# A change to a kernel

A Trainium2 kernel in raw Bass. Each change is traced through the code before it is run; then its result is given, and at the end why.

## The inputs

From the reference program:

~~~python
D_MODEL = 1024
BATCH = 1
SEQ = 1024
DEPTH = 1
DEC_BATCH = 8
DEC_SEQ = 16
PAST_LEN = 256
CHUNK = 64
RET_HEADS = 8
RET_DK = 64
RET_DV = 64
ATT_HEADS = 8
ATT_KV_HEADS = 2
ATT_HD = 64
IDX_HEADS = 8
IDX_DIM = 64
TOPK_MAX = 256
N_BUCKETS = 32
MAX_DISTANCE = 128
D_FF = 4 * D_MODEL
Q_BLOCK = 128
ROPE_BASE = 10000.0
EPS = 1e-6
RET_W = RET_HEADS * RET_DV
ATT_W = ATT_HEADS * ATT_HD
MIX_W = RET_W + ATT_W
SPLIT_SIZES = [RET_HEADS * RET_DK, RET_HEADS * RET_DK, RET_W, RET_W,
               ATT_W, ATT_KV_HEADS * ATT_HD, ATT_KV_HEADS * ATT_HD,
               IDX_HEADS * IDX_DIM, IDX_DIM, IDX_HEADS]
D_IN = sum(SPLIT_SIZES)
SPLIT_OFFSETS = [int(o) for o in np.cumsum(SPLIT_SIZES)[:-1]]
kernel_name = "hybrid_retention_dsa_stream_step"
_drawn_inputs = setup_inputs
def setup_inputs(seed: int = 0) -> dict:
    key = jax.random.key(seed)
    ks = jax.random.split(key, 16)
    nrm = lambda k, shape, s: jax.random.normal(k, shape, jnp.float32) * s
    return {
        "x_prompt": nrm(ks[0], (BATCH, SEQ, D_MODEL), 1.0),
        "x_sample": nrm(ks[1], (DEC_BATCH, DEC_SEQ, D_MODEL), 1.0),
        "state_ret": nrm(ks[2], (DEPTH, DEC_BATCH, RET_HEADS, RET_DK, RET_DV), 1.0),
        "cache_k": nrm(ks[3], (DEPTH, DEC_BATCH, PAST_LEN, ATT_KV_HEADS, ATT_HD), 1.0),
        "cache_v": nrm(ks[4], (DEPTH, DEC_BATCH, PAST_LEN, ATT_KV_HEADS, ATT_HD), 1.0),
        "cache_kidx": nrm(ks[5], (DEPTH, DEC_BATCH, PAST_LEN, IDX_DIM), 1.0),
        "w_in": nrm(ks[6], (DEPTH, D_MODEL, D_IN), D_MODEL ** -0.5),
        "w_out": nrm(ks[7], (DEPTH, MIX_W, D_MODEL), MIX_W ** -0.5),
        "w_up": nrm(ks[8], (DEPTH, D_MODEL, D_FF), D_MODEL ** -0.5),
        "w_down": nrm(ks[9], (DEPTH, D_FF, D_MODEL), D_FF ** -0.5),
        "g_pre_mix": 1.0 + nrm(ks[10], (DEPTH, D_MODEL), 0.05),
        "g_post_mix": 1.0 + nrm(ks[11], (DEPTH, D_MODEL), 0.05),
        "g_pre_ffn": 1.0 + nrm(ks[12], (DEPTH, D_MODEL), 0.05),
        "g_post_ffn": 1.0 + nrm(ks[13], (DEPTH, D_MODEL), 0.05),
        "rel_bias": nrm(ks[14], (N_BUCKETS, ATT_HEADS), 0.5),
    }
def setup_inputs(seed=0):
    import zlib
    import numpy as np
    out = dict(_drawn_inputs(seed))
    spreads = {}
    factors = {}
    for name, (base, spread) in spreads.items():
        noise = np.random.default_rng([zlib.crc32(name.encode()), seed]).standard_normal(out[name].shape)
        drawn = base * np.exp(spread * noise) if base else spread * noise
        out[name] = __import__('jax').numpy.asarray(drawn.astype(out[name].dtype))
    for name, factor in factors.items():
        out[name] = (out[name] * factor).astype(out[name].dtype)
    return out
~~~

## The kernel

This version passes the check below. Parts that the changes do not touch are left out, as marked.

~~~python
from collections import namedtuple
from contextlib import ExitStack
import concourse.bass as bass
from concourse import mybir
from concourse.alu_op_type import AluOpType as ALU
import numpy as np
ACT = mybir.ActivationFunctionType
AX = mybir.AxisListType
F32 = mybir.dt.float32
F32R = mybir.dt.float32r
I32 = mybir.dt.int32
F16 = mybir.dt.float16
BF16 = mybir.dt.bfloat16
P = 128
D = 1024
DC = D // P
SEQ, STREAMS, NEW, PAST = 1024, 8, 16, 256
PT = SEQ // P
TILES = PT + 1
TOK = TILES * P
HEADS, HD = 8, 64
PAIRS = HEADS // 2
KV = 2
CHUNK = 64
TOPK, TOPK_S = 256, (PAST + NEW) // 4
LS = PAST + NEW
BUCKETS, MAX_DIST = 32, 128
DFF = 4 * D
# ... lines 29 to 31 left out
GT = 384
# ... lines 33 to 36 left out
TOEP = 400
Z_COLS = 392
# ... lines 39 to 45 left out
def constants():
    f = np.float32
    c = {}
    c["ident"] = np.eye(P, dtype=f)
# ... lines 50 to 81 left out
    sp = np.zeros((P, 240))
# ... lines 83 to 110 left out
def hybrid_layer_kernel(nc, a, o):
    (y_p, y_s, st_p, ck_p, cv_p, ci_p, st_s, ck_s, cv_s, ci_s) = o
    x_p, x_s = a["x_prompt"][0], a["x_sample"].rearrange("b t d -> (b t) d")
# ... lines 114 to 121 left out
    def rows(p_dram, s_dram, t):
        return p_dram[t * P:(t + 1) * P] if t < PT else s_dram
    mix = nc.dram_tensor("mix_scratch", [TOK, D], F32, kind="Internal").ap()
    hres = nc.dram_tensor("h_scratch", [TOK, D], F32, kind="Internal").ap()
    aq_d = nc.dram_tensor("aq_scratch", [TOK, 4 * P], F32, kind="Internal").ap()
    iw_d = nc.dram_tensor("iw_scratch", [P, HEADS], F32, kind="Internal").ap()
    toep_d = nc.dram_tensor("toeplitz_scratch", [HEADS, NEW, TOEP + 1], F32, kind="Internal").ap()
    with ExitStack() as top:
        sems, sem_scope = {}, [top.enter_context(ExitStack())]
        def sem(name):
            if name not in sems:
                sems[name] = sem_scope[-1].enter_context(nc.semaphore(name))
            return sems[name]
        def alloc(ctx, name, shape, dt=F32):
            return ctx.enter_context(nc.sbuf_tensor(name, shape, dt))
        ident, half = alloc(top, "ident", [P, P]), alloc(top, "half", [P, 1])
        stage = alloc(top, "stage", [P, 2, D])
        under = [alloc(top, f"aT_{n}", [P, DC, SEQ], F32R) for n in ("hi", "lo")]
        phase_a = top.enter_context(ExitStack())
        first_key = lambda t: P * t * (t + 1) // 2
        scores = alloc(phase_a, "scores", [P, first_key(PT) + LS])
        score = [scores[:, first_key(t):first_key(t + 1)] for t in range(PT)] + [scores[:, first_key(PT):]]
        xs = scores[:, first_key(PT) - 4 * D:first_key(PT)].rearrange("p (b d) -> p b d", b=4)
        akT = alloc(phase_a, "akT", [P, P])
        spare, bias_s = alloc(phase_a, "spare", [P, 2048]), alloc(phase_a, "bias_s", [P, LS])
        ring_scope = phase_a.enter_context(ExitStack())
        aS = [alloc(ring_scope, f"aS_{n}", [P, DC, P], F32R) for n in ("hi", "lo")]
        ring = WeightRing(nc, ring_scope, sem, w_in, stage, spare)
        def a_tile(n, t):
            return under[n][:, :, t * P:(t + 1) * P] if t < PT else aS[n][:]
        kept = set(sems)
        sem_scope.append(ExitStack())
        index_block(nc, a, x_p, x_s, rows, sem, ident, a_tile, ring, akT, xs, score, iw_d, toep_d,
                    (ck_pf, cv_pf, ci_pf, ck_sf, cv_sf, ci_sf))
        index_scope = sem_scope.pop()
        index_sems = [n for n in sems if n not in kept]
        spent = sorted(sems[n].num for n in index_sems)
        assert len(spent) == spent[-1] - spent[0] + 1
        with ExitStack() as banks:
            bank = lambda name, n: banks.enter_context(nc.psum_tensor(name, [P, n], F32))
            wide = [bank(f"wide{i}", D) for i in range(2)]
            paired = [bank(f"paired{i}", D) for i in range(2)]
            narrow = [x[:, 512 * i:512 * (i + 1)] for x in paired for i in range(2)]
            with ExitStack() as ctx:
                retention, mask_out = retention_programs(nc, ctx, wide, narrow, a, sem, ident, a_tile, ring, score,
                                                         spare, mix, aq_d, st_p, st_s)
            ring_scope.close()
            with ExitStack() as ctx:
                attention, mT = attention_programs(
                    nc, ctx, wide, narrow, a, sem, ident, ring, mask_out, aq_d, akT, score, toep_d, spare, bias_s, mix,
                    ck_pf, cv_pf, cv_s, w_out, under, stage)
            phase_a.close()
# ... lines 174 to 176 left out
            nT = [alloc(top, f"nT_{n}", [P, DC, TOK], F32R) for n in ("hi", "lo")]
            raw_u = alloc(top, "raw_u", [P, DC, FB])
            with ExitStack() as ctx:
                output, wu0, last_tile = output_programs(nc, ctx, wide, narrow, a, x_p, x_s, rows, under, w_up, w_down, sem, ident,
                                              mix, hres, nT, raw_u, stage, mT, half)
            with ExitStack() as ctx:
                mlp = mlp_programs(nc, ctx, wide, paired, narrow, a, rows, w_up, w_down, sem, ident, nT, raw_u, stage,
# ... lines 184 to 225 left out
RING = 12
STREAM_START, STREAM_GAP = 2, 6
class WeightRing:
    def __init__(self, nc, ctx, sem, w_in, stage, spare):
# ... lines 230 to 244 left out
        ix_proj, rt_proj = sem("ix_proj"), sem("rt_proj")
        self.blocks = [dict(cols=Z_COLS, dmas=3, pieces=z_pieces, through=(ix_proj, TILES)),
                       dict(cols=512, dmas=1, pieces=plain_pieces(O_IQ), through=(ix_proj, TILES + PT - 1))]
        self.blocks += [dict(cols=512, dmas=2, pieces=retention_pieces(pr), through=(rt_proj, TILES * (pr + 1)))
# ... lines 249 to 253 left out
        self.hi = ctx.enter_context(nc.sbuf_tensor("w_hi", [P, RING, 512], F32R))
        self.lo = ctx.enter_context(nc.sbuf_tensor("w_lo", [P, RING, 512], F32R))
# ... lines 256 to 263 left out
    def wait_lo(self, eng, c):
        if c >= DC:
            eng.wait_ge(self.lo_done, c + 1 - DC // 2)
        else:
            eng.wait_ge(self.lo_dve if c % 2 else self.lo_done, c // 2 + 1)
    def load(self, sp, j):
        b, pair = self.blocks[j // (DC // 2)], j % (DC // 2)
        if j >= 4:
            before = j - 2 if j >= 6 else j - 4
            for c in (2 * before, 2 * before + 1):
                self.wait_lo(sp, c)
        for dst, src in b["pieces"](self.raw[self.slot(j)], pair):
            sp.dma_start(dst, src).then_inc(self.raw_in[self.slot(j)], 16)
    def _views(self, c):
        b = self.blocks[c // DC]
        raw = self.raw[self.slot(c // 2)][:, c % 2, 0:b["cols"]]
        hi, lo = self.hi[:, c % RING, 0:b["cols"]], self.lo[:, c % RING, 0:b["cols"]]
        if b.get("regroup"):
            raw = raw.rearrange("p (g m d) -> p g m d", g=KV, d=HD)
            hi = hi.rearrange("p (m g d) -> p g m d", g=KV, d=HD)
            lo = lo.rearrange("p (m g d) -> p g m d", g=KV, d=HD)
        return raw, hi, lo
    def split_hi(self, act, c):
        raw, hi, _ = self._views(c)
        act.wait_ge(self.raw_in[self.slot(c // 2)], self.arrived[c // 2])
        if c >= RING:
            b, d = divmod(c - RING, DC)
            if d < DC - 1:
                act.wait_ge(self.used, (DC - 1) * b + d + 1)
            else:
                act.wait_ge(*self.blocks[b]["through"])
        self.nc.scalar.activation(hi, raw, ACT.Copy).then_inc(self.hi_done, 1)
    def split_lo(self, pool, c):
        raw, hi, lo = self._views(c)
        pool.wait_ge(self.hi_done, c + 1)
        self.nc.gpsimd.tensor_tensor(lo, raw, hi.bitcast(F32), ALU.subtract).then_inc(self.lo_done, 1)
    def split_lo_dve(self, dve, c):
        raw, hi, lo = self._views(c)
        dve.wait_ge(self.hi_done, c + 1)
        self.nc.vector.tensor_tensor(lo, raw, hi.bitcast(F32), ALU.subtract).then_inc(self.lo_dve, 1)
def columns(w, c0, c1):
    return lambda pair: w[pair * 256:(pair + 1) * 256, c0:c1].rearrange("(k p) n -> p k n", k=2)
def three_products(nc, out, lhs, rhs, first, last):
    nc.tensor.matmul(out, lhs[0], rhs[0], start=first, stop=False)
    nc.tensor.matmul(out, lhs[0], rhs[1], start=False, stop=False)
    return nc.tensor.matmul(out, lhs[1], rhs[0], start=False, stop=last)
def split_points(first, units):
    plan = {u: [] for u in range(units)}
    for c in range(4):
        plan[first + c].append(c)
    plan[units - 1] += [4, 5, 6, 7]
    return plan
def index_block(nc, a, x_p, x_s, rows, sem, ident, a_tile, ring, akT, x, score, iw_d, toep_d, caches):
    ck_pf, cv_pf, ci_pf, ck_sf, cv_sf, ci_sf = caches
    QT = list(range(2, PT)) + [PT]
    NQ = len(QT)
    units_of = lambda t: [(t, h, c0, min(512, P * (t + 1) - c0)) for h in range(HEADS)
                          for c0 in range(0, P * (t + 1), 512)]
    units = [x for t in range(2, PT) for x in units_of(t)]
    NU = len(units)
    def group(n, c):
        if not 2 <= n < NQ + 1:
            return range(0)
# ... lines 327 to 329 left out
    with ExitStack() as ctx:
        sb = lambda n, s, dt=F32: ctx.enter_context(nc.sbuf_tensor(n, s, dt))
        with ExitStack() as early:
            eb = lambda n, s, dt=F32: early.enter_context(nc.sbuf_tensor(n, s, dt))
            xn, junk, gain = eb("n_xn", [P, 2, D]), eb("n_junk", [P, D]), eb("n_gain", [P, D])
# ... lines 335 to 338 left out
        toep, st = sb("toep", [HEADS, TOEP]), sb("n_st", [P, 4, TILES])
        ikT = [sb(f"ikT_{n}", [P, TOK], F32R) for n in ("hi", "lo")]
        iw = sb("iw", [P, TILES, HEADS])
        zs = sb("zs", [P, 2, Z_COLS])
        rl = sb("rl", [P, 3, 512])
        spread = sb("spread", [P, 240])
        past = sb("ix_past", [P, 2, 2, P])
# ... lines 346 to 357 stand in the diff
        iw_out, wT_in = sem("ix_iw_out"), sem("ix_wT_in")
        scored, relued, added = sem("ix_scored"), sem("ix_relued"), sem("ix_added")
        past_in = [sem("ix_past_in0"), sem("ix_past_in1")]
        p_turned, p_kept, p_kept_lo, p_new = (sem(f"ix_p_{n}") for n in ("turned", "kept", "kept_lo", "new"))
        s_scored, s_weighted, s_summed = sem("ix_s_scored"), sem("ix_s_weighted"), sem("ix_s_summed")
        s_copied = sem("ix_s_copied")
        bias_in, toep_mm, toep_sb, toep_out = (sem(f"n_{n}") for n in ("bias_in", "toep_mm", "toep_sb", "toep_out"))
# ... lines 365 to 368 left out
        blk = ctx.enter_context(nc.Block())
        @blk.sync
        def _(sp):
            def rows_in(t):
                if t >= 4:
                    sp.wait_ge(scaled, t - 3)
                sp.dma_start(x[:, t % 4], rows(x_p, x_s, t)).then_inc(x_in[t % 4], 16)
            rows_in(0)
            sp.dma_start(gain[:], broadcast_row(a["g_pre_mix"])).then_inc(norm_in, 16)
            sp.dma_start(ident[:], a["ident"]).then_inc(norm_in, 16)
            rows_in(1)
            ring.load(sp, 2)
            ring.load(sp, 3)
# ... lines 382 to 387 left out
            sp.dma_start(spread[:], a["spread"]).then_inc(const_in, 16)
            for j in (4, 5):
                ring.load(sp, j)
            def past_keys_in(s):
                if s >= 2:
                    sp.wait_ge(p_turned, s - 1)
                src = a["cache_kidx"][0, s].rearrange("(k p) d -> p k d", p=P)
# ... lines 395 to 402 stand in the diff
                for lo, hi, pd, sd in ((0, 128, ck_pf, ck_sf), (128, 256, cv_pf, cv_sf),
                                       (256, 320, ci_pf, ci_sf)):
                    sp.dma_start(rows(pd, sd, t), zs[:, t % 2, lo:hi]).then_inc(z_out[t % 2], 16)
            sp.wait_ge(evac, TILES)
            sp.dma_start(iw_d, iw[:, PT, :]).then_inc(iw_out, 16)
            sp.wait_ge(iw_out, 16)
            with nc.allow_non_contiguous_dma(reason="4 KB once"):
                for h in range(HEADS):
                    sp.dma_start(wT[NEW * h:NEW * (h + 1), :],
                                 iw_d[:, h].rearrange("(s i) -> i s", i=NEW)).then_inc(wT_in, 16)
            for j in range(8, 12):
                ring.load(sp, j)
            for s in range(2, STREAMS):
                past_keys_in(s)
            sp.wait_ge(z_out[0], 48 * 5)
            sp.wait_ge(z_out[1], 48 * 4)
# ... lines 419 to 425 stand in the diff
                    nc.scalar.activation(akT[:], tq[t % 2][:, 0:P], ACT.Copy)
                nc.scalar.activation(ikT[0][:, t * P:(t + 1) * P], tq[t % 2][:, P:2 * P],
                                     ACT.Copy).then_inc(z_kept, 1)
            def square(t):
                act.wait_ge(x_in[t % 4], 16 * (t // 4 + 1))
                if t >= 1:
                    act.wait_ge(squared, t)
                nc.scalar.activation(junk[:], x[:, t % 4], ACT.Square,
                                     accum_out=st[:, 0, t:t + 1]).then_inc(squared, 1)
            def rows_hi(t):
                for k in range(2):
                    act.wait_ge(turned, 2 * t + k + 1)
                    nc.scalar.activation(a_tile(0, t)[:, 4 * k:4 * k + 4],
                                         xbank[2 * (t % 2) + k][:].rearrange("p (c n) -> p c n", c=4),
                                         ACT.Copy).then_inc(hi_done, 1)
            def keep_z(t):
                for c in plan[t]:
                    ring.split_hi(act, DC + c)
                act.wait_ge(proj, t + 1)
# ... lines 445 to 447 left out
                nc.scalar.activation(zs[:, t % 2], pj[t % 2][:, 0:Z_COLS], ACT.Copy).then_inc(z_sb, 1)
                nc.scalar.mul(iw[:, t, :], pj[t % 2][:, Z_COLS - HEADS:Z_COLS],
                              float(HEADS ** -0.5)).then_inc(evac, 1)
            def keep_bias():
# ... lines 452 to 454 left out
                act.dma_start(toep_d[:, :, 0:TOEP], repeated(toep[:], 1, NEW)).then_inc(toep_out, 16)
            ring.load(act, 0)
            ring.load(act, 1)
            square(0)
            for c in range(2):
                ring.split_hi(act, c)
            for t in range(TILES + 3):
# ... lines 462 to 465 left out
                if t == 0:
                    for c in range(2, 4):
                        ring.split_hi(act, c)
                    square(1)
                    for c in range(4, DC):
                        ring.split_hi(act, c)
# ... lines 472 to 477 left out
            def high(n):
                act.wait_ge(proj, TILES + n + 1)
                if n >= 2:
                    act.wait_ge(q_turned, n - 1)
                nc.scalar.activation(qs[:, n % 2, :, 0], pj[(TILES + n) % 2][:].rearrange(
                    "p (h d) -> p h d", h=HEADS), ACT.Copy).then_inc(q_hi, 1)
            def keep(n):
                act.wait_ge(q_turned, n + 1)
                for k in range(2):
                    heads = slice(4 * k, 4 * k + 4)
                    if QT[n] == PT:
                        out = iqS[:].rearrange("p s (h i) -> p h s i", i=NEW)[:, heads]
                        src = tq[k][:].rearrange("p (h s i) -> p h s i", h=4, i=NEW)
                    else:
                        if n >= 2:
                            act.wait_ge(scored, group(n, DC - 1)[-1] + 1)
                        out, src = iqT[:, n % 2, heads], tq[k][:].rearrange("p (h i) -> p h i", h=4)
                    nc.scalar.activation(out, src, ACT.Copy).then_inc(q_kept, 1)
            def keep_past(s):
                act.wait_ge(p_turned, s + 1)
                if s >= 2:
                    act.wait_ge(s_scored, s - 1)
                nc.scalar.activation(kiT[0][:, s % 2, 0:PAST], tq[s % 2][:, 0:PAST], ACT.Copy).then_inc(p_kept, 1)
            for n in range(NQ + 1):
# ... lines 502 to 507 stand in the diff
                        w = units[j][3]
                        act.wait_ge(scored, j + 1)
                        if j >= 3:
                            act.wait_ge(added, j - 2)
                        nc.scalar.activation(rl[:, j % 3, 0:w], ix[j % 3][:, 0:w], ACT.Relu,
                                             scale=float(HD ** -0.5)).then_inc(relued, 1)
                if n < NQ:
# ... lines 515 to 522 stand in the diff
        def _(pool):
            def inverse_root(t):
                pool.wait_ge(squared, t + 1)
                nc.gpsimd.tensor_scalar(st[:, 1, t:t + 1], st[:, 0, t:t + 1], 1.0 / D, EPS,
                                        ALU.mult, ALU.add).then_inc(mean, 1)
                pool.wait_ge(mean, t + 1)
                nc.gpsimd.tensor_tensor(st[:, 2, t:t + 1], st[:, 1, t:t + 1], st[:, 3, t:t + 1],
                                        ALU.pow).then_inc(root, 1)
            nc.gpsimd.memset(st[:, 3, :], -0.5).then_inc(half_set, 1)
            pool.wait_ge(half_set, 1)
            inverse_root(0)
            ring.split_lo(pool, 0)
            ring.split_lo(pool, 2)
            inverse_root(1)
            ring.split_lo(pool, 4)
# ... lines 538 to 545 stand in the diff
                for k in range(2):
                    nc.gpsimd.tensor_copy(kiT[k][:, s % 2, PAST:LS], ikT[k][:, SEQ + s * NEW:SEQ + (s + 1) * NEW]
                                          .bitcast(F32)).then_inc(p_new, 1)
            for c in range(DC + 4, 2 * DC):
                ring.split_lo(pool, c)
            pool.wait_ge(z_kept_lo, TILES)
            for s in range(2):
                new_keys(s)
            for c in range(2 * DC, 3 * DC):
                ring.split_lo(pool, c)
# ... lines 556 to 558 left out
        def _(dve):
            for t in range(2):
                nc.vector.memset(score[t][:], 0.0).then_inc(s_copied, 1)
            dve.wait_ge(s_copied, 2)
            for t in range(2):
                nc.vector.memset(score[t][0:CHUNK, P * (t + 1) - CHUNK:P * (t + 1)], MASKED).then_inc(s_copied, 1)
# ... lines 565 to 571 left out
            def rows_lo(t):
                for k in range(2):
                    dve.wait_ge(hi_done, 2 * t + k + 1)
                    chunks = slice(4 * k, 4 * k + 4)
                    nc.vector.tensor_tensor(a_tile(1, t)[:, chunks],
                                            xbank[2 * (t % 2) + k][:].rearrange("p (c n) -> p c n", c=4),
                                            a_tile(0, t)[:, chunks].bitcast(F32), ALU.subtract).then_inc(lo_done, 1)
# ... lines 579 to 598 left out
            dve.wait_ge(evac, TILES)
            def low(n):
                dve.wait_ge(q_hi, n + 1)
                nc.vector.tensor_tensor(qs[:, n % 2, :, 1],
                                        pj[(TILES + n) % 2][:].rearrange("p (h d) -> p h d", h=HEADS),
                                        qs[:, n % 2, :, 0].bitcast(F32), ALU.subtract).then_inc(q_lo, 1)
# ... lines 605 to 608 left out
            for n in range(NQ + 1):
                for c in range(DC):
                    if n == NQ and c >= DC - 2:
                        past_low(c - DC + 2)
                    for j in group(n, c):
                        t, h, c0, w = units[j]
                        dve.wait_ge(relued, j + 1)
                        acc, r = score[t][:, c0:c0 + w], rl[:, j % 3, 0:w]
# ... lines 617 to 622 left out
                if group(n, DC - 1):
                    t = QT[n - 2]
                    dve.wait_ge(added, group(n, DC - 1)[-1] + 1)
                    nc.vector.memset(score[t][0:CHUNK, P * (t + 1) - CHUNK:P * (t + 1)],
                                     OUTSIDE).then_inc(s_copied, 1)
                if n < NQ:
# ... lines 629 to 643 left out
            nc.vector.tensor_copy(score[PT][:], sm[:, 0:LS]).then_inc(s_copied, 1)
            dve.wait_ge(s_copied, 3 + PT)
        @blk.tensor
        def _(pe):
            def turn(t):
# ... lines 649 to 653 left out
                nc.tensor.transpose(tq[t % 2][:, 0:P], zs[:, t % 2, 0:P], ident[:])
                nc.tensor.transpose(tq[t % 2][:, P:2 * P], zs[:, t % 2, 256:384], ident[:]).then_inc(z_turned, 1)
            def turn_rows(t):
# ... lines 657 to 659 left out
                for c in range(DC):
                    mm = nc.tensor.transpose(xbank[2 * (t % 2) + c // 4][:, (c % 4) * P:(c % 4 + 1) * P],
                                             xn[:, t % 2, c * P:(c + 1) * P], ident[:])
                    if c % 4 == 3:
                        mm.then_inc(turned, 1)
            pe.wait_ge(norm_in, 32)
            turn_rows(0)
            for t in range(TILES):
                if 1 <= t < TILES - 1:
                    turn_rows(t + 1)
                if t >= 2:
                    pe.wait_ge(evac, t - 1)
                pe.wait_ge(lo_done, 2 * (t + 1))
                for c in range(DC):
# ... lines 674 to 677 left out
                    mm = three_products(nc, pj[t % 2][:, 0:Z_COLS],
                                        [a_tile(n, t)[:, c] for n in range(2)],
                                        [ring.hi[:, c, 0:Z_COLS], ring.lo[:, c, 0:Z_COLS]],
                                        c == 0, c == DC - 1)
                    if t == TILES - 1 and c < DC - 1:
                        mm.then_inc(ring.used, 1)
                mm.then_inc(proj, 1)
# ... lines 685 to 691 left out
            def turn_queries(n):
                pe.wait_ge(q_hi, n + 1)
                pe.wait_ge(q_lo, n + 1)
                if n == 0:
                    pe.wait_ge(z_kept_lo, TILES)
                else:
                    pe.wait_ge(q_kept, 2 * n)
                for h in range(HEADS):
# ... lines 700 to 705 stand in the diff
                    pe.wait_ge(p_kept_lo, s - 1)
                nc.tensor.transpose(tq[s % 2][:, 0:P], past[:, s % 2, 0, :], ident[:])
                nc.tensor.transpose(tq[s % 2][:, P:2 * P], past[:, s % 2, 1, :], ident[:]).then_inc(p_turned, 1)
            for n in range(NQ + 1):
                if n < NQ:
                    t = QT[n]
                    if n < 2:
                        pe.wait_ge(evac, TILES - 1 + n)
                    else:
                        pe.wait_ge(q_lo, n - 1)
                for c in range(DC):
                    if n < NQ:
                        if n == 0:
                            ring.wait_lo(pe, DC + c)
                        k = (DC + c) % RING
                        mm = three_products(nc, pj[(TILES + n) % 2][:], [a_tile(n, t)[:, c] for n in range(2)],
                                            [ring.hi[:, k, :], ring.lo[:, k, :]], c == 0, c == DC - 1)
                        if c == DC - 1:
# ... lines 724 to 729 stand in the diff
                        pe.wait_ge(q_kept, 2 * NQ)
                        past_turn(c - 4)
                    for j in group(n, c):
                        tj, h, c0, w = units[j]
                        if j >= 3:
                            pe.wait_ge(relued, j - 2)
                        pe.wait_ge(q_kept, 2 * (n - 1))
# ... lines 737 to 740 left out
            pe.wait_ge(relued, NU)
            pe.wait_ge(q_kept, 2 * NQ)
            def past_sum(s):
                pe.wait_ge(s_weighted, s + 1)
                nc.tensor.matmul(sm[:, 0:LS], spread[:, 112 - NEW * s:240 - NEW * s], rls[:, s % 2, :],
                                 start=(s == 0), stop=(s == STREAMS - 1)).then_inc(s_summed, 1)
            pe.wait_ge(const_in, 16)
# ... lines 748 to 753 stand in the diff
                    pe.wait_ge(s_weighted, s - 1)
                for k in range(2):
                    mm = nc.tensor.matmul(ix[s % 2][:, 0:LS], iqS[:, s], kiT[k][:, s % 2, :],
                                          start=(k == 0), stop=(k == 1))
                mm.then_inc(s_scored, 1)
                if s >= 1:
                    past_sum(s - 1)
            past_sum(STREAMS - 1)
def retention_programs(nc, ctx, wide, narrow, a, sem, ident, a_tile, ring, score, spare, mix, aq_d, st_p, st_s):
    NR = PAIRS * TILES
    NT = NR + TILES
    FIRST = 2
    sb = lambda n, s, dt=F32: ctx.enter_context(nc.sbuf_tensor(n, s, dt))
# ... lines 767 to 792 left out
    tq, tu, pj = narrow[0], narrow[1], [narrow[3], narrow[2]]
    ts, to = (x[:].rearrange("p (b n) -> p b n", b=2) for x in wide)
    rot_in, const_in, s0_in = sem("rt_rot_in"), sem("rt_const_in"), sem("rt_s0_in")
    proj, evac = sem("rt_proj"), sem("rt_evac")
# ... lines 797 to 812 left out
    unit = lambda r: (r // TILES, r % TILES) if r < NR else (PAIRS, Q_ORDER[(r - NR) % TILES])
    def store_queries(sp, j):
        t = Q_ORDER[j]
        sp.wait_ge(evac, NR + j + 1)
        sp.dma_start(aq_d[t * P:(t + 1) * P], qkvg[:, (NR + j) % 4, :]).then_inc(aq_out[j % 4], 16)
    def sync_first(sp):
# ... lines 819 to 831 left out
        for i in range(NR + 4):
            pr, t = unit(i)
            if t in LOADS and i < NR:
                ring.load(sp, 4 * (FIRST + pr + 1) + LOADS.index(t))
            if i > NR:
                store_queries(sp, i - 1 - NR)
            r = i - 4
            if r < 0:
                continue
# ... lines 841 to 856 left out
    def sync(sp):
        for j in range(3, TILES):
            store_queries(sp, j)
        sp.wait_ge(og_out[0], 16 * (NR // 2))
        sp.wait_ge(og_out[1], 16 * (NR // 2))
    def scalar(act):
        plan = split_points(2, TILES)
        def evacuate(r):
            act.wait_ge(proj, r + 1)
            if 4 <= r < NR + 4:
                act.wait_ge(o_done, r - 3)
                act.wait_ge(sg_done, r - 3)
            elif r >= 4:
                t = r - 4 - NR
                act.wait_ge(aq_out[t % 4], 16 * (t // 4 + 1))
            nc.scalar.activation(qkvg[:, r % 4, :], pj[r % 2][:], ACT.Copy,
                                 scale=1.0 if r < NR else -1.0).then_inc(evac, 1)
            if r >= NR:
                return
            act.wait_ge(evac, r + 1)
# ... lines 877 to 880 left out
        def keep(r):
            act.wait_ge(turned, r + 1)
            if r >= 2:
                act.wait_ge(o_done, r - 1)
            nc.scalar.activation(qkT[:, r % 2], tq[:, 0:256].rearrange("p (b n) -> p b n", b=2),
                                 ACT.Copy).then_inc(kept, 1)
# ... lines 887 to 899 left out
        def count(i, n):
# ... lines 901 to 913 left out
                act.wait_ge(sl_act, done)
            nc.scalar.activation(act_junk[:, 0:P * (t + 1)], score[t][:], ACT.Sign, scale=-1.0, bias=limit,
                                 accum_out=c_sum[:, n:n + 1]).then_inc(sl_act, 1)
        for i in range(NT + 1):
            if i >= 1:
                evacuate(i - 1)
            pr, t = unit(i)
# ... lines 921 to 927 stand in the diff
            for c in splits[2:]:
                ring.split_hi(act, DC * (FIRST + pr + 1) + c)
            if 3 <= i < NR + 3:
                out(i - 3)
# ... lines 932 to 937 stand in the diff
        pool.wait_ge(pool_set, 2)
        pool.wait_ge(rot_in, 48)
        plan = split_points(2, TILES)
        def rotate(r):
            pr, t = unit(r)
            kind = int(t == PT)
            pool.wait_ge(evac, r + 1)
# ... lines 945 to 961 left out
            if kind:
                pool.wait_ge(evac, r + 1)
# ... lines 964 to 983 left out
        for i in range(NR + 3):
            if 1 <= i <= NR:
                rotate(i - 1)
            if i < NR:
                pr, t = unit(i)
                for c in plan[t]:
                    ring.split_lo(pool, DC * (FIRST + pr + 1) + c)
            if i >= 3:
                norm(i - 3)
    def mask_out(dve, n, out):
        dve.wait_ge(sl_rank, RANK_STEPS + 1)
        cells = score[SELECTED[n]][:]
        nc.vector.tensor_scalar(out, cells, rank[:, n:n + 1], MASKED, ALU.is_lt, ALU.mult).then_inc(sl_mask, 1)
    def vector(dve):
# ... lines 998 to 1003 left out
        def count(i, n):
# ... lines 1005 to 1014 left out
            cells = score[SELECTED[n]][:]
# ... lines 1016 to 1068 left out
        def classify(n):
            nonlocal classed
            cells = score[SELECTED[n]][:]
# ... lines 1072 to 1093 left out
        def rotate(r):
            pr, t = unit(r)
            dve.wait_ge(evac, r + 1)
# ... lines 1097 to 1161 left out
        for i in range(NT):
# ... lines 1163 to 1166 left out
            if 1 <= i <= NR:
                rotate(i - 1)
            if 4 <= i < NR + 4:
                finish(i - 4)
            if 1 <= i <= NR:
# ... lines 1172 to 1176 left out
            if 3 <= i < NR + 3:
# ... lines 1178 to 1182 left out
            if 2 <= i < NR + 2:
# ... lines 1184 to 1188 left out
    def tensor(pe):
        def turn(r):
# ... lines 1191 to 1193 left out
            nc.tensor.transpose(tq[:, 0:P], rotd[:, r % 3, 0:P], ident[:])
            nc.tensor.transpose(tq[:, P:2 * P], rot[:, r % 2, P:2 * P], ident[:]).then_inc(turned, 1)
# ... lines 1196 to 1221 left out
        def scores(r):
            pe.wait_ge(kept, r + 1)
            if r >= 1:
                pe.wait_ge(s_dec, r)
            for b in range(2):
                h = slice(64 * b, 64 * b + 64)
                mm = nc.tensor.matmul(ts[:, b, 0:P], qkT[h, r % 2, 1], qkT[h, r % 2, 0],
                                      start=True, stop=True)
            mm.then_inc(s_done, 1)
        def state_update(r):
# ... lines 1232 to 1236 left out
            for b in range(2):
                h = slice(64 * b, 64 * b + 64)
                k = rotd[:, r % 3, P + 64 * b:P + 64 * b + 64]
                if t == PT:
                    mm = nc.tensor.matmul(tu[h, :], k, vm[:, b].rearrange("p s e -> p (s e)"),
                                          start=True, stop=True)
                else:
                    mm = nc.tensor.matmul(tu[h, 0:HD], k, qkvg[:, r % 4, 256 + 64 * b:320 + 64 * b],
                                          start=True, stop=True)
# ... lines 1246 to 1253 stand in the diff
                    ring.wait_lo(pe, g)
                mm = three_products(nc, pj[i % 2][:], [a_tile(n, t)[:, c] for n in range(2)],
                                    [ring.hi[:, g % RING, :], ring.lo[:, g % RING, :]],
                                    c == 0, c == DC - 1)
                if i < NR and t == TILES - 1 and c < DC - 1:
# ... lines 1259 to 1272 stand in the diff
        pe.wait_ge(s1_done, PAIRS)
        pe.wait_ge(ou_done, NR)
        pe.wait_ge(evac, NT - 1)
    return Programs(sync_first, sync, scalar, gpsimd, vector, tensor), mask_out
def attention_programs(nc, ctx, wide, narrow, a, sem, ident, ring, mask_out, aq_d, akT, mask, toep_d, spare, bias_s, mix, ck_pf, cv_pf, cv_s,
                    w_out, w_mix, w_raw):
    NU = PT * HEADS
    NS = STREAMS
    KTS = [(0, P), (P, P), (2 * P, NEW)]
    sb = lambda n, s, dt=F32: ctx.enter_context(nc.sbuf_tensor(n, s, dt))
# ... lines 1283 to 1296 left out
    pr = sb("probs", [P, 3, D])
# ... lines 1298 to 1303 left out
    oa = spare[:, 0:D].rearrange("p (b n) -> p b n", b=2)
    with ExitStack() as streams_only:
        fold = streams_only.enter_context(nc.sbuf_tensor("fold", [P, STREAMS, P], F32R))
        mask_s = streams_only.enter_context(nc.sbuf_tensor("mask_s", [P, LS], F32R))
        vnew = streams_only.enter_context(nc.sbuf_tensor("vnew", [NEW, STREAMS, P], F32))
    mT = [sb(f"ob_mT_{n}", [P, DC, P], F32R) for n in ("hi", "lo")]
    qk, tp, po = wide, narrow[:3], narrow[3]
    rt_proj, rt_evac, sl_mask = sem("rt_proj"), sem("rt_evac"), sem("sl_mask")
# ... lines 1312 to 1316 left out
    q_hi, q_lo = sem("at_q_hi"), sem("at_q_lo")
# ... lines 1318 to 1353 left out
    def turned_views(n, p, part, bank):
        i = pieces_of(n).index(p)
        if i == 2:
            t = Q_ORDER[n]
            return kT[part][:, :, t * P:(t + 1) * P], bank[:, 0:2 * P].rearrange("p (g i) -> p g i", g=KV)
        rows_of = slice(0, P) if part == 0 else slice(HD, P)
        return (qT[rows_of, n % 2, 4 * i:4 * i + 4], bank[rows_of].rearrange("p (h i) -> p h i", h=4))
    skew = lambda off, dims: bass.AP(toep_d.tensor, off, dims)
# ... lines 1362 to 1381 left out
    def sync_first(sp):
# ... lines 1383 to 1385 left out
        sp.wait_ge(rt_proj, PAIRS * TILES + 1)
# ... lines 1387 to 1432 left out
    def scalar(act):
        def keep_queries(n):
            for p in pieces_of(n):
                act.wait_ge(q_turned, p + 1)
                bank = bank_of("query", p)[:]
                if n == 0:
                    nc.scalar.activation(aqS[:], bank.rearrange("p (m s i) -> p s m i", m=4, i=NEW),
                                         ACT.Copy).then_inc(q_hi, 1)
                    continue
                if n >= 3:
                    act.wait_ge(qk_done, HEADS * (n - 2))
                nc.scalar.activation(*turned_views(n, p, 0, bank), ACT.Copy).then_inc(q_hi, 1)
        def keep_keys(s):
# ... lines 1446 to 1452 left out
            nc.scalar.activation(kpT[:, s % 2, PAST:LS], akT[:, s * NEW:(s + 1) * NEW],
# ... lines 1454 to 1458 left out
        def keep_probs_s(s):
# ... lines 1460 to 1462 left out
            bank = bank_of("turned", s)
            nc.scalar.activation(psT[:, s % 2, 0:2], bank[:, 0:256].rearrange("p (k n) -> p k n", k=2),
                                 ACT.Copy)
            nc.scalar.activation(psT[0:NEW, s % 2, 2], bank[0:NEW, 256:384], ACT.Copy).then_inc(s_kept, 1)
# ... lines 1467 to 1499 left out
    def vector(dve):
# ... lines 1501 to 1557 left out
        def lower_queries(n):
            for p in pieces_of(n):
                dve.wait_ge(q_hi, p + 1)
                if n == 0:
                    continue
# ... lines 1563 to 1566 left out
                nc.vector.tensor_tensor(out, src, high.bitcast(F32), ALU.subtract).then_inc(q_lo, 1)
# ... lines 1568 to 1604 left out
    def tensor(pe):
        readers = dict(keys=k_kept, logits=s_lg, probs=p_kept, turned=s_kept, out=s_o)
        def claim(kind, n):
            i = position[kind, n]
            if i >= 3:
                kind, n = uses[i - 3]
                if kind == "query":
                    pe.wait_ge(*((q_hi, 1) if n == 0 else (q_lo, n)))
# ... lines 1613 to 1615 left out
        def queries_turn(n):
# ... lines 1617 to 1620 left out
            for i, p in enumerate(pieces_of(n)):
                bank = claim("query", p)
# ... lines 1623 to 1628 left out
                for k, block in enumerate(blocks):
                    mm = nc.tensor.transpose(bank[:, k * P:(k + 1) * P], block, ident[:])
                mm.then_inc(q_turned, 1)
        def keys_turn(s):
            bank = claim("keys", s)
            pe.wait_ge(c_in[s % 2], 32 * (s // 2 + 1))
            nc.tensor.transpose(bank[:, 0:P], kp[:, s % 2, 0], ident[:])
            nc.tensor.transpose(bank[:, P:2 * P], kp[:, s % 2, 1], ident[:]).then_inc(k_turned, 1)
# ... lines 1637 to 1647 left out
        def turn_s(s):
            bank = claim("turned", s)
            pe.wait_ge(s_exp, s + 1)
            for k, (k0, n) in enumerate(KTS):
                mm = nc.tensor.transpose(bank[0:n, k * P:(k + 1) * P], ps[:, s % 2, k0:k0 + n], ident[:])
            mm.then_inc(s_turned, 1)
        def pv_s(s):
            bank = claim("out", s)
            pe.wait_ge(s_kept, s + 1)
            pe.wait_ge(bias_in, 16)
            for k, (k0, n) in enumerate(KTS):
                for g in range(KV):
                    r = slice(64 * g, 64 * g + 64)
                    v = vp[:, s % 2, k, r] if k < 2 else vnew[:, s, r]
                    mm = nc.tensor.matmul(bank[r, 0:HD], psT[0:n, s % 2, k, r], v,
                                          start=(k == 0), stop=(k == 2))
            mm.then_inc(s_pv, 1)
        def qk_u(u):
# ... lines 1666 to 1669 left out
            pe.wait_ge(q_lo, 3 * (t + 1))
            g, m = h // 4, h % 4
            for c0 in range(0, L, 512):
                w = min(512, L - c0)
                for k in range(2):
                    mm = nc.tensor.matmul(qk[u % 2][:, c0:c0 + w], qT[:, (t + 1) % 2, KV * m + g],
                                          kT[k][:, g, c0:c0 + w], start=(k == 0), stop=(k == 1))
            mm.then_inc(qk_done, 1)
        def turn_u(u):
            t, h = head(u)
            pe.wait_ge(exp_done, u + 1)
            for n in range(first_turn[u], first_turn[u + 1]):
                _, k0, m = turns[n]
                bank = claim("probs", n)
                for k in range(m):
                    mm = nc.tensor.transpose(bank[:, k * P:(k + 1) * P],
                                             pr[:, u % 3, (k0 + k) * P:(k0 + k + 1) * P], ident[:])
                mm.then_inc(p_turned, 1)
        def pv_u(u):
# ... lines 1689 to 1694 left out
            for n in range(first_turn[u], first_turn[u + 1]):
                _, k0, m = turns[n]
                pe.wait_ge(p_kept, n + 1)
                for k in range(m):
                    g = h // 4
                    mm = nc.tensor.matmul(po[:, h * HD:(h + 1) * HD], pT[:, n % 3, k * P:(k + 1) * P],
                                          vt[:, k0 + k, 64 * g:64 * g + 64], start=(k0 + k == 0),
                                          stop=(k0 + k == t))
                mm.then_inc(pv_done, 1)
# ... lines 1704 to 1730 left out
def output_programs(nc, ctx, wide, narrow, a, x_p, x_s, rows, w, w_up, w_down, sem, ident, mix, hres, nT, raw_u, mx, mT, half):
    sb = lambda n, s, dt=F32: ctx.enter_context(nc.sbuf_tensor(n, s, dt))
    x = sb("ob_x", [P, 2, D])
    h = sb("ob_h", [P, 2, D])
    g1 = sb("ob_g1", [P, D])
    wu0 = [sb(f"wu0_{n}", [P, DC, FB], F32R) for n in ("hi", "lo")]
    g2, junk = sb("ob_g2", [P, D]), sb("ob_junk", [P, D])
# ... lines 1738 to 1749 left out
    def sync(sp):
        for g, name in ((g1, "g_post_mix"), (g2, "g_pre_ffn")):
            sp.dma_start(g[:], broadcast_row(a[name])).then_inc(gain_in, 16)
        for t in range(TILES):
# ... lines 1754 to 1757 left out
            sp.dma_start(x[:, t % 2], rows(x_p, x_s, t)).then_inc(x_in[t % 2], 16)
# ... lines 1759 to 1783 left out
    def turn(src, first_bank, done):
        for c in range(DC):
            mm = nc.tensor.transpose(tb[first_bank + c // 4][:, (c % 4) * P:(c % 4 + 1) * P],
                                     src[:, c * P:(c + 1) * P], ident[:])
            if c % 4 == 3:
                mm.then_inc(done, 1)
# ... lines 1790 to 1826 left out
    def gpsimd(pool):
# ... lines 1828 to 1834 left out
        for t in range(TILES):
            for j in range(2):
                n = 2 * t + j
                pool.wait_ge(sq_done, n + 1)
                nc.gpsimd.tensor_scalar(st[:, 3 * j + 1, t:t + 1], st[:, 3 * j, t:t + 1], 1.0 / D, EPS,
# ... lines 1840 to 1873 left out
    def tensor(pe):
# ... lines 1875 to 1880 left out
        for t in range(TILES):
# ... lines 1882 to 1885 left out
            for c, n in steps:
                if n == 0 and c % 4 == 0:
                    pe.wait_ge(m_lo, 2 * t + c // 4 + 1)
                mm = three_products(nc, yb[t % 2][:, n * 512:(n + 1) * 512], [m[:, c] for m in mT],
                                    [v[:, c, n * 512:(n + 1) * 512] for v in w], c == 0, c == DC - 1)
            mm.then_inc(y_done, 1)
# ... lines 1892 to 1896 left out
def mlp_programs(nc, ctx, wide, paired, narrow, a, rows, w_up, w_down, sem, ident, nT, raw_u, stage, half, under, wu0,
# ... lines 1898 to 1902 left out
    sb = lambda n, s, dt=F32: ctx.enter_context(nc.sbuf_tensor(n, s, dt))
    raw_d = stage
    wu, wd = zip(*(halves(x) for x in under))
    acc = sb("acc", [P, TILES, D])
    fT = [sb(f"fT_{n}", [P, 2, FC, GT], F32R) for n in ("hi", "lo")]
    rf = sb("rf", [P, 2, FC, GT])
    up = [x[:].rearrange("p (f n) -> p f n", f=FC) for x in (paired[0], wide[1])]
    dn = [wide[0], paired[1]]
# ... lines 1911 to 1914 left out
    gain, junk = (raw_u[:].rearrange("p c n -> p (c n)")[:, i * D:(i + 1) * D] for i in range(2))
# ... lines 1916 to 1930 left out
    def sync(sp):
# ... lines 1932 to 1952 left out
        for t in range(TILES):
# ... lines 1954 to 1956 left out
            sp.dma_start(rows(y_p, y_s, t), acc[:, t]).then_inc(y_out, 16)
# ... lines 1958 to 2012 left out
    def gpsimd(pool):
# ... lines 2014 to 2024 left out
        def rescale(t):
            pool.wait_ge(sq_done, t + 1)
            nc.gpsimd.tensor_scalar(st[:, 1, t:t + 1], st[:, 0, t:t + 1], 1.0 / D, EPS,
# ... lines 2028 to 2127 left out
    def tensor(pe):
        def ups(i, q, first):
# ... lines 2130 to 2139 left out
            for f in range(FC):
                for c in range(DC):
                    mm = three_products(nc, up[b][:, f, 0:GT], [v[:, c, f * P:(f + 1) * P] for v in weights],
                                        [x[:, c, g * GT:(g + 1) * GT] for x in nT], c == 0, c == DC - 1)
            mm.then_inc(up_done, 1)
        def downs(gi, di, n_step, q, first):
# ... lines 2146 to 2149 left out
            for j in range(3):
# ... lines 2151 to 2155 left out
                for m in range(2):
                    for f in range(FC):
                        mm = three_products(nc, dn[n % 2][:, m * 512:(m + 1) * 512],
# ... lines 2159 to 2161 left out
                mm.then_inc(dn_done, 1)
# ... lines 2163 to 2177 left out
_OUTS = [(1, SEQ, D), (STREAMS, NEW, D), (1, 1, HEADS, HD, HD), (1, 1, SEQ, KV, HD), (1, 1, SEQ, KV, HD),
# ... lines 2179 to 2194 left out
~~~

## The check

Each version is built for the chip and then run in the instruction-level simulator with its race detector on. The run must end, and the outputs must be finite and agree with the reference within bounds. A version can fail by a data race, a semaphore race, a deadlock, NaN or inf, wrong values, a read of memory that it has not written, or a refusal by the build. The simulator fills memory that was never written with NaN and refuses most reads of bytes that still belong to an earlier tile.

## Change 1, to the kernel above

~~~diff
--- before.py
+++ after.py
@@ -346,12 +346,12 @@
         kiT = [sb(f"kiT_{n}", [P, 2, LS], F32R) for n in ("hi", "lo")]
         rls = sb("rls", [P, 2, LS])
         wT = sb("wT", [P, STREAMS])
-        pj = [ctx.enter_context(nc.psum_tensor(f"ix_pj{i}", [P, 512], F32)) for i in range(2)]
         tq = [ctx.enter_context(nc.psum_tensor(f"ix_tq{i}", [P, 512], F32)) for i in range(2)]
         ix = [ctx.enter_context(nc.psum_tensor(f"ix_ps{i}", [P, 512], F32)) for i in range(3)]
         sm = ctx.enter_context(nc.psum_tensor("ix_sum", [P, 512], F32))
+        pj = [ctx.enter_context(nc.psum_tensor(f"ix_pj{i}", [P, 512], F32)) for i in (1, 0)][::-1]
         const_in = sem("ix_const_in")
-        proj, evac = sem("ix_proj"), sem("ix_evac")
+        proj, evac, rt_proj = sem("ix_proj"), sem("ix_evac"), sem("rt_proj")
         z_sb, z_out = sem("ix_z_sb"), [sem("ix_z_out0"), sem("ix_z_out1")]
         z_turned, z_kept, z_kept_lo = sem("ix_z_turned"), sem("ix_z_kept"), sem("ix_z_kept_lo")
         q_hi, q_lo, q_turned, q_kept = (sem(f"ix_q_{n}") for n in ("hi", "lo", "turned", "kept"))
@@ -395,8 +395,8 @@
                 for b in range(2):
                     sp.dma_start(past[:, s % 2, :, 64 * b:64 * b + 64], src).then_inc(past_in[s % 2], 16)
             for t in range(TILES):
-                if t in (3, 5):
-                    ring.load(sp, 6 + (t == 5))
+                if t in (4, 6):
+                    ring.load(sp, 6 + (t == 6))
                 if t >= PT - 1:
                     past_keys_in(t - PT + 1)
                 sp.wait_ge(z_sb, t + 1)
@@ -419,7 +419,7 @@
             sp.wait_ge(toep_out, 16)
         @blk.scalar
         def _(act):
-            plan = split_points(1, TILES)
+            plan = split_points(2, TILES)
             def keep_turned(t):
                 act.wait_ge(z_turned, t + 1)
                 if t == PT:
@@ -502,6 +502,8 @@
                 for c in range(DC):
                     if c == 2 and n >= 1:
                         keep(n - 1)
+                    if n == NQ and c < 4:
+                        ring.split_hi(act, 2 * DC + 4 + c)
                     if n == NQ and c in (5, 6):
                         keep_past(c - 5)
                     for j in group(n, c):
@@ -515,8 +517,6 @@
                     high(n)
                 if 1 <= n <= 4:
                     ring.split_hi(act, 2 * DC + n - 1)
-            for c in range(4, DC):
-                ring.split_hi(act, 2 * DC + c)
             for s in range(2, STREAMS):
                 keep_past(s)
         @blk.gpsimd
@@ -538,8 +538,8 @@
             ring.split_lo(pool, 6)
             for t in range(2, TILES):
                 inverse_root(t)
-                if t >= 4 and t - 4 < 4:
-                    ring.split_lo(pool, DC + t - 4)
+                if t >= 5:
+                    ring.split_lo(pool, DC + t - 5)
             def new_keys(s):
                 if s >= 2:
                     pool.wait_ge(s_scored, s - 1)
@@ -700,6 +700,16 @@
                     mm = nc.tensor.transpose(tq[h // 4][:, h % 4 * P:(h % 4 + 1) * P],
                                              qs[:, n % 2, h].rearrange("p k d -> p (k d)").bitcast(F32), ident[:])
                 mm.then_inc(q_turned, 1)
+            def ahead(r, c):
+                if c == 0:
+                    pe.wait_ge(q_lo, NQ - 1 + r)
+                if r == 0:
+                    ring.wait_lo(pe, 2 * DC + c)
+                k = (2 * DC + c) % RING
+                mm = three_products(nc, pj[r][:], [a_tile(n, r)[:, c] for n in range(2)],
+                                    [ring.hi[:, k, :], ring.lo[:, k, :]], c == 0, c == DC - 1)
+                if c == DC - 1:
+                    mm.then_inc(rt_proj, 1)
             def past_turn(s):
                 pe.wait_ge(past_in[s % 2], 32 * (s // 2 + 1))
                 if s >= 2:
@@ -724,6 +734,8 @@
                             mm.then_inc(proj, 1)
                         elif n == NQ - 1:
                             mm.then_inc(ring.used, 1)
+                    else:
+                        ahead(n - NQ, c)
                     if c == 2 and n >= 1:
                         turn_queries(n - 1)
                     if n == NQ and c in (4, 5):
@@ -748,6 +760,7 @@
             for s in range(STREAMS):
                 if 2 <= s + 1 < STREAMS:
                     past_turn(s + 1)
+                ahead(1, s)
                 pe.wait_ge(p_kept_lo, s + 1)
                 pe.wait_ge(p_new, 2 * (s + 1))
                 if s >= 2:
@@ -921,7 +934,7 @@
             splits = plan[t] if i < NR else []
             for c in splits[:2]:
                 ring.split_hi(act, DC * (FIRST + pr + 1) + c)
-            if 2 <= i < NR + 2:
+            if 3 <= i < NR + 2:
                 keep(i - 2)
             if i < NT:
                 count(i, BY_DVE)
@@ -932,6 +945,8 @@
             if i < NT:
                 count(i, BY_DVE + 1)
                 count(i, BY_DVE + 2)
+            if i == 2:
+                keep(0)
     def gpsimd(pool):
         nc.gpsimd.memset(half[:], -0.5).then_inc(pool_set, 1)
         nc.gpsimd.memset(qm[:], 0.0).then_inc(pool_set, 1)
@@ -1246,8 +1261,9 @@
             mm.then_inc(o_done, 1)
         for i in range(NT):
             pr, t = unit(i)
-            if i >= 2:
-                pe.wait_ge(evac, i - 1)
+            if i < 2:
+                continue
+            pe.wait_ge(evac, i - 1)
             for c in range(DC):
                 g = DC * (FIRST + pr) + c
                 if i % TILES == 0:
@@ -1259,14 +1275,16 @@
                     mm.then_inc(ring.used, 1)
                 if c == DC - 1:
                     mm.then_inc(proj, 1)
-                if c == 0 and 2 <= i < NR + 2:
+                if c == (0 if i > 2 else DC - 1) and i < NR + 2:
                     turn(i - 2)
+                if i == 3 and c == 1:
+                    scores(0)
                 if c != 4:
                     continue
                 if 3 <= i < NR + 3:
                     weighted_values(i - 3)
                     from_state(i - 3)
-                if 2 <= i < NR + 2:
+                if 3 <= i < NR + 2:
                     scores(i - 2)
                 if 3 <= i < NR + 3:
                     state_update(i - 3)
~~~

### Trace

1. The hunks in order.
 - PSUM: `pj` is allocated last and reversed; `rt_proj` is named in the index block.
 - Sync: `ring.load` 6 and 7 move from t = 3, 5 to t = 4, 6.
 - Scalar: the index plan starts at unit 2 instead of 1.
 - Scalar: splits of chunks 20..23 move from after the n loop into n == NQ, c < 4.
 - Pool: chunks 8..11 are split at t = 5..8 instead of 4..7.
 - PE: new `ahead(r, c)` writes `pj[r]` and increments `rt_proj`; it is called at n == NQ and in the stream loop.
 - Retention scalar: `keep(0)` goes to the end of i = 2.
 - Retention PE: units 0 and 1 are skipped, `turn(0)` moves to c = 7 of i = 2, and `scores(0)` to i = 3, c = 1.

2. Do the banks agree across the phases? In allocation order tq is 0, 1; ix is 2, 3, 4; sm is 5; `ix_pj1` is 6; `ix_pj0` is 7. The `[::-1]` makes `pj[0]` bank 7 and `pj[1]` bank 6. Next come wide 0-1 and 2-3, paired 4-5 and 6-7, so narrow is 4, 5, 6, 7. Retention's `pj = [narrow[3], narrow[2]]` is banks 7 and 6. Unit 0 lands in bank 7 and unit 1 in bank 6, where `evacuate(0)` and `evacuate(1)` read `pj[r % 2]`. The data crosses from `ix_pj*` to `paired1` with no write between, since PE skips i = 0, 1 and the first new write, i = 2 to bank 7, waits `evac` 1. The accesses go by address and the bytes are fully written, all 512 columns. The names differ, but the new name has no write pending, so the contents stand.

3. Does `rt_proj` survive the phase change? `WeightRing.__init__` already calls `sem("rt_proj")`, before `kept = set(sems)`. It is therefore outside `index_sems`, and `spent` stays contiguous. Its increments come from PE only: two in the index block, then i = 2.. in retention, so unit i still makes it i + 1. `TILES * (pr + 1)` and attention's `PAIRS * TILES + 1` keep their meaning.

4. `ahead` against the readers of `pj`. NQ = 7. Query unit n uses `pj[(9 + n) % 2]`: n = 5 gives 0, n = 6 gives 1. `ahead(0, 0)` waits `q_lo` 6, which is `low(5)` finished, and that waited `q_hi` for `high(5)`. `ahead(1, 0)` waits `q_lo` 7, `low(6)`. Both banks are free of readers.

5. Operands of `ahead`. Units 0 and 1 of pair 0 use tiles 0 and 1 and chunks DC * FIRST + c = 16..23; `a_tile(n, r)` and `(2 * DC + c) % RING` = 4..11 match. r = 0 waits the lo half of each chunk; r = 1 runs later on PE with all eight awaited. STREAMS = DC = 8, so `ahead(1, s)` covers c = 0..7 exactly and increments at s = 7. The open accumulation in bank 6 meets other groups only in banks 0..5. The Trainium skill's PSUM page says `first_mm` clears bits over its own 2 KiB bank, so neither the open sum in sm nor this one is disturbed.

6. Can n == NQ deadlock? PE at c = 4 needs lo of chunk 20, `lo_done` 17. Scalar splits 20 at c = 0, 21 at 1, 22 at 2 (after `keep(6)`), 23 at 3. Their waits are `used` 8..11, given by PE at n = 6, c = 0..3. `keep(6)` needs `q_turned` 7 from PE c = 2, which needs only chunk 18, split at n = 3. Relus for c = 0..3 need PE scores at those c, with chunks 16..19 ready. Raw chunks 20..23 are loads 10 and 11, waiting lo of 16..19. Pool reaches 16..23 after `new_keys(0)` and `new_keys(1)`, which have no stream waits. No cycle. At PE c = 4, `past_turn(0)` needs `q_kept` 14, from that same `keep(6)`; scalar's `keep_past` is at c = 5, later than all four splits.

7. Shifted index splits. The plan becomes units 2..5 for chunks 8..11 and unit 8 for 12..15; pool splits 8..11 at t = 5, 6, 7, 8. Load 6 at sync t = 4 waits lo of 8 and 9: hi 9 is in `keep_z(3)`, pool's t = 6 needs `squared` 7. The stores missing by then start at z(4), and `zs` slot reuse would first block `keep_z(6)`. Load 7 at t = 6 waits 10 and 11: hi 11 is in `keep_z(5)`, pool t = 8 needs `squared` 9; only `keep_z(8)` would want z(6). `keep_z(8)` splits 12..15 from loads 6 and 7, both issued by then. The exact place of the squares is left out, but each wait moved by one unit together with its producer.

8. Retention start. PE i = 2 waits `evac` 1; scalar's `evacuate(0)` and `evacuate(1)` need `rt_proj` 1 and 2, already there. PE i = 2 finishes its products, then `turn(0)` at c = 7. Scalar's `keep(0)` waits `turned` 1, and only then comes `evacuate(2)`, needing `rt_proj` 3, incremented ahead of that turn. PE i = 3 waits `evac` 2, does `turn(1)` at c = 0, `scores(0)` at c = 1 with `kept` 1, then at c = 4 the values of 0 and `scores(1)`, which needs `s_dec` 1 and `kept` 2. `keep(1)` at scalar i = 3 follows `evacuate(2)`. The single `tq` bank is written by `turn(1)` only after `keep(0)` if the hidden waits of `turn` require it, as the unmoved r, r + 1 sequence does; the order keep(0) then turn(1) remains reachable.

9. Does vector stall on `scores(0)`? At its i = 2 `rotate(1)` stands ahead of the block opening `if 2 <= i < NR + 2`, where the decay of 0 would wait. So `turn(1)` gets its rotation before that wait. The scalar counts of i = 2 now precede `keep(0)`; whether one waits for something vector does after that block is in left-out lines. In the printed loop the selection work at 1163-1166 stands ahead of it, so no cycle is shown.

10. Coverage: turns 0 at i = 2 and 1..35 at i = 3..37; scores 0 at i = 3 c = 1 and 1..35 at c = 4; keeps 0 at i = 2 and 1..35 after. None is lost or doubled. The removed `wait_lo` for i = 0 and the `used` increments are covered: unit 8, which makes them, still runs.

11. No failure follows from the printed lines. The riskiest new access is retention's read of banks 7 and 6 written in the index block; the reversed allocation and the waits on `rt_proj` 1 and 2 close it. The residual doubt is the hidden waits of `count` and `turn`. The forecast is a pass.

Verdict before the run: it passes the check (chance of passing: 79 in 100).

### Result

The version read memory that it had not written, or went out of bounds.

~~~text
RuntimeError: Attempt to read data for psum tensor paired1 (id: 12) accessed memory that's potentially conflicting with
  - ix_pj0 (line 352, 
~~~

## Trying a fix

The message, cut after "line 352", says that a read through `paired1` touches bytes that still belong to `ix_pj0`. In the index block `ahead(0, c)` writes unit 0 through `ix_pj0`. Retention skips units 0 and 1 on PE, so `evacuate(0)` reads that sum through `narrow[3]`, the second half of `paired1`, before anything was written under that name. Equal addresses, which the reversed `pj` line of the change supplies, do not hand ownership over; step 2 of the trace took them as enough. `evacuate(1)` would meet `ix_pj1` through `narrow[2]` in the same way. The repair must give both phases one tensor. Allocating `paired1` before the index block and taking `pj` as its halves, second half first, mends both units and keeps the work ahead.

~~~diff
--- before.py
+++ after.py
@@ -138,4 +138,5 @@
         stage = alloc(top, "stage", [P, 2, D])
         under = [alloc(top, f"aT_{n}", [P, DC, SEQ], F32R) for n in ("hi", "lo")]
+        paired1 = top.enter_context(nc.psum_tensor("paired1", [P, D], F32))
         phase_a = top.enter_context(ExitStack())
         first_key = lambda t: P * t * (t + 1) // 2
@@ -153,5 +154,5 @@
         sem_scope.append(ExitStack())
         index_block(nc, a, x_p, x_s, rows, sem, ident, a_tile, ring, akT, xs, score, iw_d, toep_d,
-                    (ck_pf, cv_pf, ci_pf, ck_sf, cv_sf, ci_sf))
+                    (ck_pf, cv_pf, ci_pf, ck_sf, cv_sf, ci_sf), paired1)
         index_scope = sem_scope.pop()
         index_sems = [n for n in sems if n not in kept]
@@ -161,5 +162,5 @@
             bank = lambda name, n: banks.enter_context(nc.psum_tensor(name, [P, n], F32))
             wide = [bank(f"wide{i}", D) for i in range(2)]
-            paired = [bank(f"paired{i}", D) for i in range(2)]
+            paired = [bank("paired0", D), paired1]
             narrow = [x[:, 512 * i:512 * (i + 1)] for x in paired for i in range(2)]
             with ExitStack() as ctx:
@@ -314,5 +315,5 @@
     plan[units - 1] += [4, 5, 6, 7]
     return plan
-def index_block(nc, a, x_p, x_s, rows, sem, ident, a_tile, ring, akT, x, score, iw_d, toep_d, caches):
+def index_block(nc, a, x_p, x_s, rows, sem, ident, a_tile, ring, akT, x, score, iw_d, toep_d, caches, shared):
     ck_pf, cv_pf, ci_pf, ck_sf, cv_sf, ci_sf = caches
     QT = list(range(2, PT)) + [PT]
@@ -350,5 +351,5 @@
         ix = [ctx.enter_context(nc.psum_tensor(f"ix_ps{i}", [P, 512], F32)) for i in range(3)]
         sm = ctx.enter_context(nc.psum_tensor("ix_sum", [P, 512], F32))
-        pj = [ctx.enter_context(nc.psum_tensor(f"ix_pj{i}", [P, 512], F32)) for i in (1, 0)][::-1]
+        pj = [shared[:, 512 * i:512 * (i + 1)] for i in (1, 0)]
         const_in = sem("ix_const_in")
         proj, evac, rt_proj = sem("ix_proj"), sem("ix_evac"), sem("rt_proj")
~~~

Both phases now write and read one tensor, so no earlier tile owns the bytes that `evacuate(0)` and `evacuate(1)` read, and `pj[0]` is the second half in both. PSUM holds: 2 + 2 + 3 + 1 banks in the index block, 2 + 4 + 2 after it. The later tensors move to other banks, which likely matters little across the block end. The remaining risk is a left-out wait of `count` or `turn` that the first fault hid. A pass is likely. Chance of passing: 82 in 100.

The patched version passed the check.

The run confirms that one tensor shared by both phases satisfies the check, and no second fault showed; the patched version was not run on a chip. The patch only quiets the check: the instructions, their order and their waits stay the same, and only the tensor's name and scope and the placement in banks differ. It gives up no part of the change: PE still computes units 0 and 1 in the index block. `paired1` now stays allocated in `top`. The forecast's doubt about `count` and `turn` guessed at left-out lines.

## Why change 1 failed

The deciding rule is in the stated check: the simulator refuses most reads of bytes that still belong to an earlier tile. Before the change, retention's own PE loop wrote units 0 and 1 through `narrow[3]` and `narrow[2]` before scalar read them. The PSUM page of the Trainium skill says that nothing resets data within a process, and `rt_proj` orders the read after the products, so the printed lines show no wrong value.

On a chip. Only the checker objects to this; by the code and the pages no harm to the result on a chip follows (not run).

The trace in hindsight. Step 2 went wrong. It found the banks right and then closed with "The accesses go by address and the bytes are fully written" and "The names differ, but the new name has no write pending, so the contents stand." That treats equal addresses as equal ownership. The code showed `ix_pj{i}` entered on the index block's `ctx` and `paired{i}` created afterwards under `banks`. The absence of a write under the new name, cited as comfort, was the fault.

Step 11 repeated the error: it named this very read as the riskiest access and closed it with the reversed allocation and the waits on `rt_proj`, which settle address and order and leave ownership open. Its doubt about the hidden waits of `count` and `turn` did not come true: the patched version leaves that order as it was and passed.

Step 5's conclusion about `first_mm` is unaffected.

To carry over. When a change lets one phase's result in PSUM or SBUF be read in the next, check that writer and reader use one tensor; matching banks and ordered semaphores do not satisfy a checker that tracks which tensor owns the bytes.
